# A change to a kernel

A Trainium2 kernel in Tile for eight cores. Each change is traced through the code before it is run; then its result is given, and at the end why.

## The inputs

From the reference program:

~~~python
D_MODEL = 1024
BATCH = 1
SEQ = 2048
DEPTH = 1
HEAD_DIM = 64
SB_HEADS = 8
SB_WIDTH = SB_HEADS * HEAD_DIM
DIFF_HEADS = 4
DIFF_QK_WIDTH = DIFF_HEADS * 2 * HEAD_DIM
DIFF_V_DIM = 2 * HEAD_DIM
DIFF_WIDTH = DIFF_HEADS * DIFF_V_DIM
BLOCK_Q = 128
NORM_EPS = 1e-6
SPLIT_SIZES = (SB_WIDTH, SB_WIDTH, SB_WIDTH, SB_WIDTH,
               DIFF_QK_WIDTH, DIFF_QK_WIDTH, DIFF_WIDTH, DIFF_WIDTH,
               D_MODEL, D_MODEL)
IN_COLS = sum(SPLIT_SIZES)
kernel_name = "stickbreak_diffattn_gated_hybrid"
_drawn_inputs = setup_float32
def setup_float32(seed: int = 0) -> dict:
    key = jax.random.key(0)
    ks = jax.random.split(key, 14)
    f32 = jnp.float32
    nrm = lambda k, shape, s: jax.random.normal(k, shape, f32) * s
    return {
        "x": nrm(ks[0], (BATCH, SEQ, D_MODEL), 1.0),
        "pre_norm_g": 1.0 + nrm(ks[1], (DEPTH, D_MODEL), 0.02),
        "w_in": nrm(ks[2], (DEPTH, D_MODEL, IN_COLS), D_MODEL ** -0.5),
        "b_gate": nrm(ks[3], (DEPTH, 2 * D_MODEL), 0.02),
        "lambda_q1": nrm(ks[4], (DEPTH, HEAD_DIM), 0.1),
        "lambda_k1": nrm(ks[5], (DEPTH, HEAD_DIM), 0.1),
        "lambda_q2": nrm(ks[6], (DEPTH, HEAD_DIM), 0.1),
        "lambda_k2": nrm(ks[7], (DEPTH, HEAD_DIM), 0.1),
        "subln_g": 1.0 + nrm(ks[8], (DEPTH, DIFF_V_DIM), 0.02),
        "w_o_sb": nrm(ks[9], (DEPTH, SB_WIDTH, D_MODEL), SB_WIDTH ** -0.5),
        "w_o_diff": nrm(ks[10], (DEPTH, DIFF_WIDTH, D_MODEL), DIFF_WIDTH ** -0.5),
        "w_out": nrm(ks[11], (DEPTH, D_MODEL, D_MODEL), D_MODEL ** -0.5),
        "post_norm_g": 1.0 + nrm(ks[12], (DEPTH, D_MODEL), 0.02),
    }
def setup_float32(seed=0):
    import zlib
    import numpy as np
    out = dict(_drawn_inputs(seed))
    spreads = {}
    factors = {'b_gate': 8.0,
     'lambda_k1': 3.14,
     'lambda_q2': 3.304,
     'subln_g': 4.951,
     'post_norm_g': 4.086}
    for name, (base, spread) in spreads.items():
        noise = np.random.default_rng([zlib.crc32(name.encode()), seed]).standard_normal(out[name].shape)
        drawn = base * np.exp(spread * noise) if base else spread * noise
        out[name] = __import__('jax').numpy.asarray(drawn.astype(out[name].dtype))
    for name, factor in factors.items():
        out[name] = (out[name] * factor).astype(out[name].dtype)
    return out
def setup_inputs():
    return {k: jnp.asarray(v).astype(jnp.bfloat16) for k, v in setup_float32(0).items()}
~~~

## The kernel

This version passes the check below.

~~~python
import contextlib
import itertools
from types import SimpleNamespace
import numpy as np
import concourse.bass as bass
from concourse import mybir
from concourse.libnrt import PhysicalAddress
from concourse.replica_groups import get_dma_mask_from_physical, logical_to_physical_core_id
AF = mybir.ActivationFunctionType
ALU = mybir.AluOpType
AX = mybir.AxisListType
BF = mybir.dt.bfloat16
F16 = mybir.dt.float16
F32 = mybir.dt.float32
I32 = mybir.dt.int32
GROUPS = [list(range(8))]
NEG = -30000.0
EPS = 1e-6
SAFE_BITS = int(np.float32(48.0).view(np.int32))
def input_shard_spec():
    return {}
def _const_table():
    i = np.arange(128)
    l, j = i[:, None], i[None, :]
    eye = (l == j).astype(np.float32)
    tri = (l >= j).astype(np.float32)
    shift = (l == j - 1).astype(np.float32) - eye
    carry = ((l == 127) & (j == 0)).astype(np.float32)
    last = np.broadcast_to(l == 127, (128, 128)).astype(np.float32)
    m_sb = (l < j).astype(np.float32)
    m_inc = (l <= j).astype(np.float32)
    m_dr = np.where(j > l, NEG, 0.0)
    return np.concatenate([eye, tri, shift, carry, last, m_sb, m_inc, m_dr], 1).astype(np.float16)
def _aug_table():
    pos = np.arange(2048)
    lo, hi, one, zero = pos % 128, pos // 128 * 128, np.ones(2048), np.zeros(2048)
    per_core = []
    for core in range(8):
        s = 2.0 ** (-2.0 * (core // 2 + 1))
        k = np.stack([one, s * lo, s * hi, one, one])
        q = np.stack([zero, one, one, -s * lo, -s * hi])
        per_core.append(np.concatenate([k, q], 1))
    return np.stack(per_core).astype(np.float16)
def _chunks(blocks):
    pairs = [(b, kb) for b in blocks for kb in range(b, -1, -1)]
    return [pairs[i:i + 4] for i in range(0, len(pairs), 4)]
PIECES = {1: 2, 0: 4}
CH = {1: _chunks(range(8, 16)), 0: _chunks((7, 0, 6, 1, 5, 2, 4, 3))}
def kernel(tc, ins, outs):
    nc = tc.nc
    E = mybir.EngineType
    pid = nc.sync.partition_id()
    x, w_in = ins["x"], ins["w_in"]
    out = outs[0]
    ctab = nc.inline_tensor(_const_table())
    atab = nc.inline_tensor(_aug_table())
    es = contextlib.ExitStack()
    with es:
        cst = es.enter_context(tc.sbuf_pool(name="cst", bufs=1))
        wk = es.enter_context(tc.sbuf_pool(name="wk", bufs=2))
        rowp = tc.sbuf_pool(name="rowp", bufs=1)
        rp = rowp.__enter__()
        ct = cst.tile([128, 8, 128], F16, name="ct")
        nc.scalar.dma_start(out=ct[:, 0, :], in_=ctab[:, 0:128])
        eye, tri, shift, carry, last, m_sb, m_inc, m_dr = (ct[:, i, :] for i in range(8))
        pg = cst.tile([128, 8], BF, name="pg")
        nc.scalar.dma_start(out=pg[:], in_=ins["pre_norm_g"][0, :].rearrange("(d p) -> p d", p=128))
        sg = cst.tile([128, 128], BF, name="sg")
        nc.scalar.dma_start(out=sg[:], in_=ins["subln_g"][0:1, :].to_broadcast([128, 128]))
        lamv = cst.tile([128, 4, 64], BF, name="lamv")
        xin = cst.tile([128, 2, 1024], BF, name="xin")
        for h in range(2):
            nc.sync.dma_start(out=xin[:, h, :], in_=x[0, bass.ds(pid * 128 + h * 1024, 128), :])
        wz = [rp.tile([128, 8, 512], BF, name=f"wz{i}") for i in range(2)]
        wg = [cst.tile([128, 2, 8, 512], BF, name=f"wg{i}") for i in range(2)]
        wqk = cst.tile([128, 8, 256], BF, name="wqk")
        wv = cst.tile([128, 8, 128], BF, name="wv")
        w_r = w_in[0].rearrange("(d p) c -> p d c", p=128)
        for i, c0 in enumerate((1536, 3584)):
            nc.sync.dma_start(out=wz[i][:], in_=w_r[:, :, c0:c0 + 512])
        for i, c0 in enumerate((2048, 0, 2560, 512)):
            nc.sync.dma_start(out=wqk[:, :, i * 64:i * 64 + 64], in_=w_r[:, :, bass.ds(pid * 64 + c0, 64)])
        kT = cst.tile([128, 2048], F16, name="kT")
        qT = cst.tile([128, 2048], F16, name="qT")
        kS = cst.tile([128, 2048], F16, name="kS")
        qS = cst.tile([128, 2048], F16, name="qS")
        sqt = cst.tile([128, 2, 512], BF, name="sqt")
        own = cst.tile([128, 2, 8, 128], BF, name="own")
        hTs = [cst.tile([128, 8, 8, 128], BF, name=f"hT{h}") for h in range(2)]
        eyeb = cst.tile([128, 128], BF, name="eyeb")
        nc.vector.tensor_copy(eyeb[:], eye)
        epsc = cst.tile([128, 2], F32, name="epsc")
        nc.vector.memset(epsc[:, 0:1], EPS)
        nc.vector.memset(epsc[:, 1:2], 4 * EPS)
        pgf = cst.tile([128, 8], F32, name="pgf")
        zro = cst.tile([128, 8], F32, name="zro")
        nc.vector.memset(zro[:], 0.0)
        bd = cst.tile([128, 2, 128], BF, name="bd")
        vtx = cst.tile([128, 16, 64], BF, name="vtx")
        vrx = cst.tile([128, 16, 64], BF, name="vrx")
        vs = cst.tile([128, 16, 65], F16, name="vs")
        dv = cst.tile([128, 16, 65], F16, name="dv")
        va = cst.tile([128, 16, 129], BF, name="va")
        G = cst.tile([128, 16, 17], F32, name="G")
        gT = cst.tile([128, 16, 256], F16, name="gT")
        zs = cst.tile([128, 2, 512], BF, name="zs")
        zd = cst.tile([128, 2, 4, 128], BF, name="zd")
        lam = cst.tile([128, 4], F32, name="lam")
        bg = cst.tile([128, 16], BF, name="bg")
        bgf = cst.tile([128, 16], F32, name="bgf")
        png = cst.tile([128, 1024], BF, name="png")
        mx = cst.tile([128, 8], F32, name="mx")
        mxb = cst.tile([128, 1], BF, name="mxb")
        ssl = cst.tile([128, 1], F32, name="ssl")
        with tc.psum_pool(name="pp", bufs=1, reuse_waits="tile") as pp:
            turn = itertools.cycle(("uf", "ad"))
            pj = lambda: next(turn)
            ss = cst.tile([128, 2], F32, name="ss")
            rstd = cst.tile([128, 2], F32, name="rstd")
            nc.gpsimd.tensor_copy(pgf[:], pg[:])
            nc.gpsimd.memset(sqt[:], 0.0)
            for _ in range(9):
                wm = pp.tile([128, 512], F32, name="wm", tag="b", bufs=4)
                nc.tensor.matmul(wm[:], lhsT=sqt[:, 0, 0:128], rhs=sqt[:, 0, :], start=True, stop=True)
            for h in range(2):
                sq = rp.tile([128, 1024], BF, name="sq", bufs=2)
                if h == 0:
                    nc.vector.scalar_tensor_tensor(out=sq[:], in0=xin[:, h, :], scalar=1.0, in1=xin[:, h, :], op0=ALU.mult, op1=ALU.mult, accum_out=ss[:, h:h + 1])
                else:
                    nc.scalar.activation(sq[:], xin[:, h, :], AF.Square, accum_out=ss[:, h:h + 1])
                nc.scalar.activation(rstd[:, h:h + 1], ss[:, h:h + 1], AF.Sqrt, scale=1.0 / 1024, bias=epsc[:, 0:1])
                nc.vector.reciprocal(rstd[:, h:h + 1], rstd[:, h:h + 1])
                hn = rp.tile([128, 1024], BF, name="hn", bufs=2)
                nc.vector.tensor_scalar(out=hn[:], in0=xin[:, h, :], scalar1=rstd[:, h:h + 1], scalar2=None, op0=ALU.mult)
                tp = pp.tile([128, 8, 128], BF, name="tp", tag=pj(), bufs=2)
                for d in range(8):
                    nc.tensor.transpose(tp[:, d, :], hn[:, d * 128:(d + 1) * 128], eyeb[:])
                nc.vector.tensor_tensor(out=own[:, h, 0:4], in0=tp[:, 0:4], in1=pg[:, 0:4].unsqueeze(2).to_broadcast([128, 4, 128]), op=ALU.mult)
                for d in range(4, 8):
                    nc.scalar.activation(own[:, h, d], tp[:, d], AF.Copy, scale=pgf[:, d:d + 1])
            with tc.collective(replica_groups=GROUPS, shared_outs=[t[:] for t in hTs], sems=4) as cc:
                parts = [(h, slice(d, d + 4)) for h in range(2) for d in (0, 4)]
                incs = [cc.remote_dma_broadcast_einops(hTs[h][:, :, ds], own[:, h, ds], remote_sem=sem, repeat="R p d f -> S p R d f") for (h, ds), sem in zip(parts, cc.sems)]
                for (h, ds), sem, inc in zip(parts, cc.sems, incs):
                    cc.wait_inc(sem, inc, acquire=[hTs[h][:, :, ds]])
            nc.vector.tensor_copy(wv[0:1, 0, 0:1], own[0:1, 1, 0, 0:1])
            nc.sync.dma_start(out=wv[:, :, 0:64], in_=w_r[:, :, bass.ds(pid * 64 + 1024, 64)])
            nc.sync.dma_start(out=wv[:, :, 64:128], in_=w_r[:, :, bass.ds(pid * 64 + 3072, 64)])
            nc.sync.dma_start(out=ct[:, 1:8], in_=ctab[:, 128:1024].rearrange("p (a b) -> p a b", a=7))
            aug = atab[bass.ds(pid, 1), :, :].rearrange("a r c -> (a r) c")
            nc.sync.dma_start(out=kT[64:69, :], in_=aug[:, 0:2048])
            nc.sync.dma_start(out=qT[64:69, :], in_=aug[:, 2048:4096])
            nc.sync.dma_start(out=bg[:], in_=ins["b_gate"][0, :].rearrange("(c p) -> p c", p=128))
            for i, n in enumerate(("lambda_q1", "lambda_k1", "lambda_q2", "lambda_k2")):
                nc.sync.dma_start(out=lamv[:, i, :], in_=ins[n][0:1, :].to_broadcast([128, 64]))
            nc.sync.dma_start(out=png[:], in_=ins["post_norm_g"][0:1, :].to_broadcast([128, 1024]))
            nc.gpsimd.memset(va[:, :, 128:129], 1.0)
            nc.gpsimd.memset(G[:], 1.0)
            nc.gpsimd.memset(vs[:, :, 64:65], 0.0)
            nc.gpsimd.tensor_copy(dv[:, :, 64:65], ct[:, 0, 0:1].unsqueeze(1).to_broadcast([128, 16, 1]))
            nc.gpsimd.memset(bd[:], 0.0)
            nc.gpsimd.memset(bd[0:64, 0, 0:64], 8.0)
            nc.gpsimd.memset(bd[64:128, 0, 64:128], 0.125)
            nc.gpsimd.memset(bd[:, 1, :], 1.0 / 128)
            def zproj(h, i):
                zp = pp.tile([128, 512], F32, name="zp", tag=pj(), bufs=2)
                for d in range(8):
                    nc.tensor.matmul(zp[:], lhsT=own[:, h, d, :], rhs=wz[i][:, d, :], start=d == 0, stop=d == 7)
                th = wk.tile([128, 512], F32, name="th", bufs=1)
                nc.scalar.activation(th[:], zp[:], AF.Tanh, scale=0.5)
                if i == 0:
                    nc.vector.scalar_tensor_tensor(out=zs[:, h], in0=th[:], scalar=1.0, in1=zp[:], op0=ALU.add, op1=ALU.mult)
                else:
                    nc.vector.scalar_tensor_tensor(out=th[:], in0=th[:], scalar=1.0, in1=zp[:], op0=ALU.add, op1=ALU.mult)
                    nc.vector.scalar_tensor_tensor(out=zd[:, h], in0=th[:].rearrange("p (a b) -> p a b", a=4), scalar=0.4, in1=sg[:].unsqueeze(1).to_broadcast([128, 4, 128]), op0=ALU.mult, op1=ALU.mult)
            for i in range(2):
                for h in range(2):
                    zproj(h, i)
            rowp.__exit__(None, None, None)
            spp = es.enter_context(tc.sbuf_pool(name="spp", bufs=1, reuse_waits="tile"))
            sps = {h: spp.tile([128, sum(len(c) for c in CH[h]) * 128], F16, name=f"sp{h}") for h in range(2)}
            def proj(t):
                hT, s0 = hTs[t // 2], 4 * (t % 2)
                sl = slice(t * 512, t * 512 + 512)
                pss = {}
                def mm(m, ds):
                    if m not in pss:
                        pss[m] = pp.tile([128, 4, 128], F32, name="ps", tag=pj(), bufs=2)
                    ps = pss[m]
                    for d in ds:
                        nc.tensor.matmul(ps[:], lhsT=wqk[:, d, m * 128:m * 128 + 128], rhs=hT[:, s0:s0 + 4, d, :], start=d == 0, stop=d == 7)
                def qk(m, dst, dstS, ds=range(8)):
                    mm(m, ds)
                    psf = pss[m][:].rearrange("p a b -> p (a b)")
                    sc = 0.125 if m == 0 else 1.0
                    nc.vector.tensor_scalar(out=dst[0:64, sl], in0=psf[0:64], scalar1=sc, scalar2=None, op0=ALU.mult)
                    for r in (64, 0):
                        if t < 2:
                            nc.scalar.activation(dstS[r:r + 64, sl], psf[64:128], AF.Copy, scale=sc)
                        else:
                            nc.vector.tensor_scalar(out=dstS[r:r + 64, sl], in0=psf[64:128], scalar1=sc, scalar2=None, op0=ALU.mult)
                    r0 = 64 * m
                    nc.vector.tensor_tensor(out=sqt[r0:r0 + 64, t % 2, :], in0=dst[0:64, sl], in1=dst[0:64, sl], op=ALU.mult)
                def v():
                    pv = pp.tile([128, 4, 128], F32, name="pv", tag=pj(), bufs=2)
                    for i in range(4):
                        for d in range(8):
                            nc.tensor.matmul(pv[:, i, :], lhsT=hT[:, s0 + i, d, :], rhs=wv[:, d, :], start=d == 0, stop=d == 7)
                    b = slice(4 * t, 4 * t + 4)
                    nc.vector.tensor_scalar(out=vs[:, b, 0:64], in0=pv[:, :, 0:64], scalar1=0.5, scalar2=None, op0=ALU.mult)
                    nc.vector.tensor_copy(vtx[:, b, :], pv[:, :, 64:128])
                def diff():
                    pd = pp.tile([128, 4, 64], F32, name="pd", tag=pj(), bufs=2)
                    for i in range(4):
                        b = 4 * t + i
                        nc.tensor.matmul(pd[:, i, :], lhsT=shift, rhs=vs[:, b, 0:64], start=True, stop=b == 0)
                        if b:
                            nc.tensor.matmul(pd[:, i, :], lhsT=carry, rhs=vs[:, b - 1, 0:64], start=False, stop=True)
                    nc.vector.tensor_copy(dv[:, 4 * t:4 * t + 4, 0:64], pd[:])
                def bound():
                    sqs = sqt[:, t % 2, :]
                    pb = pp.tile([128, 512], F32, name="pb", tag=pj(), bufs=2)
                    nc.tensor.matmul(pb[:], lhsT=bd[:, 0, :], rhs=sqs, start=True, stop=True)
                    nc.vector.reduce_max(mx[:, t:t + 1], pb[:], axis=AX.X)
                return [lambda **a: qk(0, qT, qS, **a), lambda **a: qk(1, kT, kS, **a), v, diff, bound, mm]
            def zbatch(cs):
                zz = [pp.tile([128, 4, 128], F32, name="z", tag="b", bufs=4) for _ in cs]
                for c in range(0, len(cs), 2):
                    for i in range(4):
                        for r, (h, ch), z in zip((0, 64), cs[c:c + 2], zz[c:c + 2]):
                            if i < len(CH[h][ch]):
                                b, kb = CH[h][ch][i]
                                nc.tensor.matmul(z[:, i, :], lhsT=kS[r:r + 64, kb * 128:kb * 128 + 128], rhs=qS[r:r + 64, b * 128:b * 128 + 128], start=True, stop=True)
                for (h, ch), z in zip(cs, zz):
                    pairs = CH[h][ch]
                    n = len(pairs)
                    nc.scalar.activation(sps[h][:, ch * 512:ch * 512 + n * 128].rearrange("p (a b) -> p a b", b=128), z[:, 0:n, :], AF.Softplus)
                    for i, (b, kb) in enumerate(pairs):
                        if b == kb:
                            blk = sps[h][:, ch * 512 + i * 128:ch * 512 + i * 128 + 128]
                            nc.gpsimd.tensor_tensor(out=blk, in0=blk, in1=m_sb, op=ALU.mult)
            pr = [proj(t) for t in range(4)]
            zc = [(h, c) for h in range(2) for c in range(len(CH[h]))]
            zb = [lambda cs=zc[i:i + 4]: zbatch(cs) for i in range(0, len(zc), 4)]
            rcv = [{lo: cst.tile([128, 8, w], F16, name=f"rcv{h}{lo}") for lo, w in ((0, 64), (64, 128))} for h in range(2)]
            block = tc.collective(replica_groups=GROUPS, shared_outs=[vrx[:]] + [rcv[1][lo][:] for lo in (0, 64)], sems=3)
            cc1 = block.__enter__()
            for t in wg:
                nc.gpsimd.tensor_copy(t[0:1, 0:2, 0, 0:1], hTs[1][0:1, 0, 0:2, 0:1])
            for i in range(4):
                nc.sync.dma_start(out=wg[i // 2][:, i % 2], in_=w_r[:, :, 4096 + 512 * i:4608 + 512 * i])
            nc.gpsimd.tensor_scalar(out=bgf[:], in0=bg[:], scalar1=0.5, scalar2=None, op0=ALU.mult)
            def weave(a, b):
                o, j = [], 0
                for i, f in enumerate(a):
                    o.append(f)
                    while j * len(a) < (i + 1) * len(b):
                        o.append(b[j])
                        j += 1
                return o
            (q0, k0, v0, d0, b0, m0), (q1, k1, v1, d1, b1, m1), (q2, k2, v2, d2, b2, _), (q3, k3, v3, d3, b3, _) = pr
            gps = []
            def early_gate(c):
                gp = pp.tile([128, 2, 128], F32, name="gpe", tag="ad", bufs=2)
                for d in range(8):
                    nc.tensor.matmul(gp[:], lhsT=wg[0][:, 0, d, c * 128:c * 128 + 128], rhs=own[:, :, d, :], start=d == 0, stop=d == 7)
                gps.append(gp)
            order = [lambda m=m, i=i: m(i, range(4)) for m in (m0, m1) for i in range(2)]
            order += [lambda f=f: f(ds=range(4, 8)) for f in (q0, k0, q1, k1)]
            def risk_bound():
                nc.vector.reduce_max(mx[:, 4:5], mx[:, 0:4], axis=AX.X)
                nc.vector.tensor_copy(mxb[:], mx[:, 4:5])
                pf = pp.tile([128, 1], F32, name="pf", tag="uf", bufs=2)
                nc.tensor.matmul(pf[:], lhsT=bd[:, 1, :], rhs=mxb[:], start=True, stop=True)
                nc.vector.tensor_copy(mx[:, 5:6], pf[:])
            order += weave([q2, k2, v0, b0], zb[:2]) + weave([q3, k3, d0, v1, b1], zb[2:4])
            order += [zb[4], v3, d1, zb[5], v2, b3, b2, zb[6], d3, d2, zb[7], lambda: early_gate(0), zb[8], risk_bound, lambda: early_gate(1)]
            with tc.manual_schedule(engines={E.PE, E.Activation, E.DVE}):
                for f in order:
                    f()
            wo = hTs[0][:].rearrange("p a b c -> p (a b c)").rearrange("p (m k d) -> p m k d", m=2, k=4)
            wout = hTs[1][:].rearrange("p a b c -> p (a b c)").rearrange("p (k d) -> p k d", k=8)
            nc.sync.dma_start(out=wo[:, 0], in_=ins["w_o_sb"][0].rearrange("(k p) d -> p k d", p=128))
            nc.sync.dma_start(out=wo[:, 1], in_=ins["w_o_diff"][0].rearrange("(k p) d -> p k d", p=128))
            nc.sync.dma_start(out=wout[:], in_=ins["w_out"][0].rearrange("(k p) d -> p k d", p=128))
            lp = wk.tile([128, 2, 64], F32, name="lp", bufs=1)
            nc.gpsimd.tensor_tensor(out=lp[:, 0, :], in0=lamv[:, 0, :], in1=lamv[:, 1, :], op=ALU.mult)
            nc.gpsimd.tensor_tensor(out=lp[:, 1, :], in0=lamv[:, 2, :], in1=lamv[:, 3, :], op=ALU.mult)
            for arm in tc.SwitchCoreId([E.Pool], n=128):
                rank, base = arm.logical % 8, arm.logical - arm.logical % 8
                me, peer = (logical_to_physical_core_id(base + r, arm.node_id_4) for r in (rank, rank ^ 1))
                dst = PhysicalAddress.from_phys(peer, node_id=arm.node_id_4)
                cc1.remote_dma(vrx[:], vtx[:], remote_sem=cc1.sems[2], pid=dst.pnc, routing_id=dst.rid, dma_engine_mask=get_dma_mask_from_physical(me, peer))
                cc1.wait_inc(cc1.sems[2], bin(get_dma_mask_from_physical(peer, me)).count("1"), acquire=[vrx[:]])
            nc.gpsimd.tensor_copy(va[:, :, 0:64], vtx[:])
            nc.gpsimd.tensor_copy(va[:, :, 64:128], vrx[:])
            risk = nc.values_load(mx[0:1, 5:6].bitcast(I32), min_val=0, max_val=2 ** 31 - 1)
            with tc.If(risk > SAFE_BITS):
                nm = spp.tile([128, 65], F16, name="nm")
                nc.vector.memset(nm[:], 0.0)
                mrow = spp.tile([128, 4], F32, name="mrow")
                for b in range(16):
                    nk = (b + 1) * 128
                    cs = list(range(0, nk, 512))
                    for c in cs:
                        n = min(512, nk - c)
                        ms = pp.tile([128, 512], F32, name="ms", tag=pj(), bufs=2)
                        nc.tensor.matmul(ms[:, 0:n], lhsT=qT[0:69, b * 128:b * 128 + 128], rhs=kT[0:69, c:c + n], start=True, stop=c != cs[-1])
                        if c == cs[-1]:
                            nc.tensor.matmul(ms[:, n - 128:n], lhsT=eye, rhs=m_dr, start=False, stop=True)
                        nc.vector.reduce_max(mrow[:, c // 512:c // 512 + 1], ms[:, 0:n], axis=AX.X)
                    nc.vector.reduce_max(nm[:, 64:65], mrow[:, 0:len(cs)], axis=AX.X)
                    pm = pp.tile([128, 128], F32, name="pm", tag=pj(), bufs=2)
                    nc.tensor.matmul(pm[0:65, :], lhsT=nm[:], rhs=eye, start=True, stop=True)
                    nc.vector.tensor_scalar(out=qT[64:65, b * 128:b * 128 + 128], in0=pm[64:65, :], scalar1=-1.0, scalar2=None, op0=ALU.mult)
            pe = pp
            snd = [{lo: src[:, lo * 8:lo * 8 + 8 * w].rearrange("p (a b) -> p a b", a=8) for lo, w in ((0, 64), (64, 128))} for src in (kS, qS)]
            accs = {}
            ads = {}
            def gate(c):
                t = {}
                def mm():
                    t[0] = pe.tile([128, 2, 128], F32, name="gp", tag="uf", bufs=2)
                    for d in range(8):
                        nc.tensor.matmul(t[0][:], lhsT=wg[c // 8][:, (c // 4) % 2, d, (c % 4) * 128:(c % 4) * 128 + 128], rhs=own[:, :, d, :], start=d == 0, stop=d == 7)
                def evac():
                    nc.scalar.activation(gT[:, c, :].rearrange("p (a b) -> p a b", a=2), t[0][:], AF.Tanh, scale=0.5, bias=bgf[:, c:c + 1])
                return mm, evac
            def sb_job(h, c):
                pairs = CH[h][c]
                n = len(pairs)
                d = {}
                def fill():
                    C = pe.tile([128, 4, 128], F32, name="C", tag="b", bufs=4)
                    nc.tensor.matmul(C[:, 0:n, :], lhsT=tri, rhs=sps[h][:, c * 512:c * 512 + n * 128], start=True, stop=True)
                    d["C"] = C
                def act():
                    P = wk.tile([128, 4, 128], F16, name="P", bufs=4)
                    nc.scalar.activation(P[:, 0:n, :], d["C"][:, 0:n, :], AF.Exp, scale=-1.0)
                    d["P"] = P
                def av():
                    for lo in range(0, n, 4):
                        part(lo, min(n, lo + 4))
                def part(lo, hi):
                    U = pe.tile([128, 4, 128], F32, name="U", tag="uf", bufs=2)
                    for i in range(lo, hi):
                        b, kb = pairs[i]
                        nc.tensor.matmul(U[:, i - lo, 0:65], lhsT=d["P"][:, i, :], rhs=dv[:, kb, :], start=True, stop=b != kb)
                        if b == kb:
                            nc.tensor.matmul(U[:, i - lo, 0:65], lhsT=last, rhs=vs[:, b, :], start=False, stop=True)
                    i = lo
                    while i < hi:
                        b, kb = pairs[i]
                        m = min(hi - i, kb + 1)
                        g0, u = b - kb, i - lo
                        Tm = wk.tile([128, 4, 64], F32, name="Tm", bufs=6)
                        if kb > 0:
                            nc.vector.tensor_tensor_scan(out=G[:, b, g0 + 1:g0 + 1 + m], data0=U[:, u:u + m, 64], data1=zro[:, 0:m], initial=G[:, b, g0:g0 + 1] if g0 else 1.0, op0=ALU.mult, op1=ALU.add)
                        nc.vector.tensor_tensor(out=Tm[:, 0:m, :], in0=U[:, u:u + m, 0:64], in1=G[:, b, g0:g0 + m].unsqueeze(2).to_broadcast([128, m, 64]), op=ALU.mult)
                        w = m
                        while w > 1:
                            k = w // 2
                            nc.gpsimd.tensor_tensor(out=Tm[:, 0:k, :], in0=Tm[:, 0:k, :], in1=Tm[:, w - k:w, :], op=ALU.add)
                            w -= k
                        res = Tm[:, 0, :]
                        done = kb + 1 == m
                        if b in accs:
                            nc.gpsimd.tensor_tensor(out=snd[h][0][:, b % 8, :] if done else res, in0=res, in1=accs[b], op=ALU.add)
                        elif done:
                            nc.gpsimd.tensor_copy(snd[h][0][:, b % 8, :], res)
                        accs[b] = res
                        i += m
                return fill, act, av
            def df_job(h, c):
                pairs = CH[h][c]
                n = len(pairs)
                d = {}
                def fill():
                    S = pe.tile([128, 4, 128], F32, name="S", tag="b", bufs=4)
                    for i, (b, kb) in enumerate(pairs):
                        nc.tensor.matmul(S[:, i, :], lhsT=kT[0:69, kb * 128:kb * 128 + 128], rhs=qT[0:69, b * 128:b * 128 + 128], start=True, stop=True)
                    d["S"] = S
                def act():
                    p = wk.tile([128, 4, 128], BF, name="p", bufs=4)
                    nc.scalar.activation(p[:, 0:n, :], d["S"][:, 0:n, :], AF.Exp)
                    for i, (b, kb) in enumerate(pairs):
                        if b == kb:
                            nc.vector.scalar_tensor_tensor(out=p[:, i, :], in0=p[:, i, :], scalar=1e38, in1=m_inc, op0=ALU.min, op1=ALU.mult)
                    d["p"] = p
                def av():
                    for i, (b, kb) in enumerate(pairs):
                        if b == kb:
                            ads[b] = pe.tile([128, 129], F32, name="ad", tag="ad", bufs=2)
                        ad = ads[b][:]
                        nc.tensor.matmul(ad, lhsT=d["p"][:, i, :], rhs=va[:, kb, :], start=b == kb, stop=kb == 0)
                        if kb == 0:
                            rl = wk.tile([128, 1], F32, name="rl", bufs=4)
                            nc.vector.reciprocal(rl[:], ad[:, 128:129])
                            nc.vector.tensor_scalar(out=snd[h][64][:, b % 8, :], in0=ad[:, 0:128], scalar1=rl[:], scalar2=None, op0=ALU.mult)
                return fill, act, av
            def exchange(cc, h):
                los = (0, 64)
                incs = [cc.remote_dma_broadcast_einops(rcv[h][lo][:], snd[h][lo], remote_sem=cc.sems[i], rearrange="R p S f -> S p R f") for i, lo in enumerate(los)]
                for i, lo in enumerate(los):
                    cc.wait_inc(cc.sems[i], incs[i], acquire=[rcv[h][lo][:]])
            al = [t.rearrange("p (r d) -> p r d", r=8) for t in (sps[1][:, 4096:12288].bitcast(BF), wg[0][:].rearrange("p a b c -> p (a b c)"))]
            def gather(cc, sems, h, fin):
                n = 1024 // PIECES[h]
                pieces = [slice(c, c + n) for c in range(0, 1024, n)]
                for arm in tc.SwitchCoreId([E.Pool], n=128):
                    rank, base = arm.logical % 8, arm.logical - arm.logical % 8
                    ph = [logical_to_physical_core_id(base + r, arm.node_id_4) for r in range(8)]
                    if rank:
                        dst = PhysicalAddress.from_phys(ph[0], node_id=arm.node_id_4)
                        m = get_dma_mask_from_physical(ph[rank], ph[0])
                        for cs, sem in zip(pieces, sems):
                            cc.remote_dma(al[h][:, rank, cs], fin[:, cs], remote_sem=sem, pid=dst.pnc, routing_id=dst.rid, dma_engine_mask=m)
                    else:
                        cc.wait_entry_barrier(synchronizes=[al[h]])
                        tot = sum(bin(get_dma_mask_from_physical(ph[r], ph[0])).count("1") for r in range(1, 8))
                        for cs, sem in zip(pieces, sems):
                            cc.wait_inc(sem, tot, acquire=[al[h][:, 1:8, cs]])
                nc.sync.dma_start(out=out[0, h * 1024:h * 1024 + 128, :], in_=fin[:])
                for cs in pieces:
                    nc.sync.dma_start(out=out[0, h * 1024 + 128:h * 1024 + 1024, cs].rearrange("(r p) d -> p r d", p=128), in_=al[h][:, 1:8, cs])
            def final(h):
                ys = {}
                oT = {}
                d = {}
                def pre_sb():
                    osb = wk.tile([128, 8, 64], BF, name="osb")
                    nc.vector.tensor_tensor(out=osb[:], in0=rcv[h][0][:], in1=zs[:, h].rearrange("p (a b) -> p a b", a=8), op=ALU.mult)
                    d[0] = osb[:].rearrange("p a b -> p (a b)")
                def pre_df(newton):
                    eng = nc.gpsimd if newton else nc.vector
                    pair = rcv[h][64][:].rearrange("p (a m) f -> p a m f", m=2)
                    dd = spp.tile([128, 4, 128], F32, name="dd", bufs=1)
                    dz = wk.tile([128, 512], F32, name="th", bufs=1)[:].rearrange("p (a b) -> p a b", a=4)
                    s4 = wk.tile([128, 2, 4], F32, name="s4")
                    r4 = wk.tile([128, 4], F32, name="r4")
                    odf = wk.tile([128, 4, 128], BF, name="odf")
                    d['r4'] = r4[:, 0:1]
                    d[1] = odf[:].rearrange("p a b -> p (a b)")
                    def sub(c):
                        nc.vector.scalar_tensor_tensor(out=dd[:, :, c:c + 64], in0=pair[:, :, 1, 64 - c:128 - c], scalar=lam[:, 3:4], in1=pair[:, :, 0, c:c + 64], op0=ALU.mult, op1=ALU.add)
                    def sqr(a):
                        d2 = wk.tile([128, 128], F32, name="d2", bufs=2)
                        if newton or a < 2:
                            nc.vector.scalar_tensor_tensor(out=d2[:], in0=dd[:, a], scalar=1.0, in1=dd[:, a], op0=ALU.mult, op1=ALU.mult, accum_out=s4[:, 0, a:a + 1])
                        else:
                            nc.scalar.activation(d2[:], dd[:, a], AF.Square, accum_out=s4[:, 0, a:a + 1])
                    def times_z():
                        eng.tensor_tensor(out=dz, in0=dd[:], in1=zd[:, h], op=ALU.mult)
                    def scale():
                        eng.tensor_tensor(out=odf[:], in0=dz, in1=r4[:].unsqueeze(2).to_broadcast([128, 4, 128]), op=ALU.mult)
                    if not newton:
                        def root():
                            nc.scalar.activation(s4[:, 1], s4[:, 0], AF.Sqrt, scale=1.0 / 128, bias=epsc[:, 0:1])
                            nc.vector.reciprocal(r4[:], s4[:, 1])
                        return [lambda: sub(0), lambda: sub(64), lambda: sqr(2), lambda: sqr(3), lambda: sqr(0), lambda: sqr(1), times_z, root, scale]
                    v, y = s4[:, 1], r4[:]
                    t = wk.tile([128, 4], F32, name="nt")
                    steps = [lambda: nc.vector.tensor_scalar(out=v, in0=s4[:, 0], scalar1=1.0 / 128, scalar2=EPS, op0=ALU.mult, op1=ALU.add),
                             lambda: nc.vector.tensor_scalar(out=y.bitcast(I32), in0=v.bitcast(I32), scalar1=-0.5, scalar2=float(0x5f3759df), op0=ALU.mult, op1=ALU.add)]
                    for _ in range(2):
                        steps += [lambda: nc.vector.tensor_tensor(out=t[:], in0=y, in1=y, op=ALU.mult),
                                  lambda: nc.vector.scalar_tensor_tensor(out=t[:], in0=t[:], scalar=-0.5, in1=v, op0=ALU.mult, op1=ALU.mult),
                                  lambda: nc.vector.scalar_tensor_tensor(out=y, in0=t[:], scalar=1.5, in1=y, op0=ALU.add, op1=ALU.mult)]
                    return [lambda: sub(0), lambda: sub(64)] + [lambda a=a: sqr(a) for a in range(4)] + [steps[0], times_z] + steps[1:] + [scale]
                def tr(m):
                    tp = pe.tile([128, 4, 128], BF, name="tp2", tag="uf", bufs=2)
                    for a in range(4):
                        nc.tensor.transpose(tp[:, a, :], d[m][:, a * 128:a * 128 + 128], eyeb[:])
                    oT[m] = wk.tile([128, 4, 128], BF, name="oT", bufs=3)
                    nc.vector.tensor_copy(oT[m][:], tp[:])
                def y(m, q):
                    if q == 0:
                        ys[m] = spp.tile([128, 8, 128], BF, name="yg", bufs=2)
                    yp = pe.tile([128, 4, 128], F32, name="y", tag="uf", bufs=2)
                    for i in range(4):
                        dcol = (4 * q + i) * 128
                        for a in range(4):
                            nc.tensor.matmul(yp[:, i, :], lhsT=wo[:, m, a, dcol:dcol + 128], rhs=oT[m][:, a, :], start=a == 0, stop=a == 3)
                    c0 = 8 * m + 4 * q
                    nc.vector.scalar_tensor_tensor(out=ys[m][:, 4 * q:4 * q + 4], in0=gT[:, c0:c0 + 4, h * 128:h * 128 + 128], scalar=1.0, in1=yp[:], op0=ALU.add, op1=ALU.mult)
                def merge(q):
                    q4 = slice(4 * q, 4 * q + 4)
                    nc.vector.tensor_tensor(out=ys[0][:, q4], in0=ys[0][:, q4], in1=ys[1][:, q4], op=ALU.add)
                ssq = wk.tile([128, 4], F32, name="ssq")
                pos, fo = [], sps[1][:, h * 2048:h * 2048 + 2048].bitcast(F32)
                def po(c):
                    p = pe.tile([128, 512], F32, name="po", tag="b", bufs=4)
                    for k in range(8):
                        nc.tensor.matmul(p[:], lhsT=ys[0][:, k, :], rhs=wout[:, k, c * 512:c * 512 + 512], start=k == 0, stop=k == 7)
                    sqo = spp.tile([128, 512], BF, name="sqo")
                    nc.scalar.activation(sqo[:], p[:], AF.Square, accum_out=ssq[:, c:c + 1])
                    if c == 0:
                        nc.vector.tensor_scalar(out=ssq[:, 2:3], in0=ssq[:, 0:1], scalar1=1.0 / 1024, scalar2=4 * EPS, op0=ALU.mult, op1=ALU.add)
                    pos.append(p)
                def fo_mul(c):
                    cs = slice(c * 512, c * 512 + 512)
                    nc.vector.tensor_tensor(out=fo[:, cs], in0=pos[c][:], in1=png[:, cs], op=ALU.mult)
                def aside(c):
                    cs = slice(c * 512, c * 512 + 512)
                    nc.scalar.activation(fo[:, cs], pos[c][:], AF.Copy)
                    nc.gpsimd.tensor_tensor(out=fo[:, cs], in0=fo[:, cs], in1=png[:, cs], op=ALU.mult)
                def scale_aside():
                    fc = spp.tile([128, 1024], BF, name="fin", bufs=2)
                    for c in range(2):
                        cs = slice(c * 512, c * 512 + 512)
                        nc.scalar.activation(fo[:, cs], fo[:, cs], AF.Copy, scale=ssq[:, 3:4])
                        nc.gpsimd.tensor_tensor(out=fc[:, cs], in0=fo[:, cs], in1=xin[:, h, cs], op=ALU.add)
                    return fc
                def rst():
                    nc.scalar.activation(ssq[:, 2:3], ssq[:, 1:2], AF.Sqrt, scale=1.0 / 1024, bias=ssq[:, 2:3])
                    nc.vector.reciprocal(ssq[:, 3:4], ssq[:, 2:3])
                def scale_out():
                    n = 1024 // PIECES[h]
                    fc = spp.tile([128, 1024], BF, name="fin", bufs=2)
                    for c in range(0, 1024, n):
                        cs = slice(c, c + n)
                        nc.vector.scalar_tensor_tensor(out=fc[:, cs], in0=fo[:, cs], scalar=ssq[:, 3:4], in1=xin[:, h, cs], op0=ALU.mult, op1=ALU.add)
                    return fc
                return SimpleNamespace(d=d, pre_sb=pre_sb, pre_df=pre_df, tr=tr, y=y, merge=merge, po=po, rst=rst, scale_out=scale_out, fo=fo_mul, aside=aside, scale_aside=scale_aside)
            def units(h, lead):
                sb = [sb_job(h, c) for c in range(len(CH[h]))]
                df = [df_job(h, c) for c in range(len(CH[h]))]
                o = []
                for i in range(len(sb) + lead):
                    if i < len(sb):
                        o.append(sb[i])
                    if i >= lead:
                        o.append(df[i - lead])
                return o
            def run(jobs, extra):
                for j in jobs[:3]:
                    j[0]()
                for i, (f, a, v) in enumerate(jobs):
                    if i + 3 < len(jobs):
                        jobs[i + 3][0]()
                    a()
                    for g in extra.get(i, ()):
                        g()
                    v()
            fs = {h: final(h) for h in range(2)}
            f, g = fs[1], fs[0]
            with tc.manual_schedule(engines={E.PE, E.Activation, E.DVE}):
                def gates(ids, step):
                    fill = {}
                    for n, i in enumerate(ids):
                        mm, evac = gate(i)
                        fill.setdefault(step * n, []).append(mm)
                        fill.setdefault(step * n + 1, []).append(evac)
                    return fill
                fill = gates(range(2, 9), 7)
                for c, gp in enumerate(gps):
                    fill.setdefault(c, []).insert(0, lambda c=c, gp=gp: nc.scalar.activation(gT[:, c, :].rearrange("p (a b) -> p a b", a=2), gp[:], AF.Tanh, scale=0.5, bias=bgf[:, c:c + 1]))
                run(units(1, 1), fill)
                exchange(cc1, 1)
                block.__exit__(None, None, None)
                for i in range(2):
                    nc.vector.reduce_sum(lam[:, i:i + 1], lp[:, i, :], axis=AX.X)
                nc.scalar.activation(lam[:, 0:2], lam[:, 0:2], AF.Exp)
                nc.vector.tensor_tensor(out=lam[:, 2:3], in0=lam[:, 1:2], in1=lam[:, 0:1], op=ALU.subtract)
                nc.vector.tensor_scalar(out=lam[:, 3:4], in0=lam[:, 2:3], scalar1=-0.2, scalar2=None, op0=ALU.add)
                fill = gates(range(9, 16), 2)
                fill.setdefault(8, []).append(f.pre_sb)
                fill.setdefault(15, []).append(lambda: f.tr(0))
                steps = f.pre_df(True)
                for i in range(len(steps)):
                    fill.setdefault(8 + i * 9 // len(steps), []).append(steps[i])
                run(units(0, 2), fill)
            with tc.manual_schedule(engines={E.PE, E.Activation, E.DVE, E.Pool}):
                with tc.collective(replica_groups=GROUPS, shared_outs=[rcv[0][lo][:] for lo in (0, 64)] + al, sems=8) as cc:
                    exchange(cc, 0)
                    nc.scalar.activation(ssl[:], f.d['r4'], AF.Sqrt)
                    f.y(0, 0)
                    f.y(0, 1)
                    f.tr(1)
                    for q in range(2):
                        f.y(1, q)
                        f.merge(q)
                    g.pre_sb()
                    for w in g.pre_df(False):
                        w()
                    f.po(0)
                    f.aside(0)
                    g.tr(0)
                    f.po(1)
                    f.rst()
                    f.aside(1)
                    fin = f.scale_aside()
                    g.y(0, 0)
                    g.tr(1)
                    g.y(0, 1)
                    for q in range(2):
                        g.y(1, q)
                        g.merge(q)
                    gather(cc, cc.sems[2:4], 1, fin)
                    g.po(0)
                    g.fo(0)
                    g.po(1)
                    g.fo(1)
                    g.rst()
                    gather(cc, cc.sems[4:8], 0, g.scale_out())
~~~

## The check

Each version is built for the chip and then run in the instruction-level simulator with its race detector on. The run must end, and the outputs must be finite and agree with the reference within bounds. A version can fail by a data race, a semaphore race, a deadlock, NaN or inf, wrong values, a read of memory that it has not written, or a refusal by the build. The simulator fills memory that was never written with NaN and refuses most reads of bytes that still belong to an earlier tile. Tile gives a tile its slot at its first write; tiles of one tag take their slots in the order in which the code first writes them, while other ready work may be reordered; a deadlock over slots is found when the kernel is built.

## Change 1, to the kernel above

~~~diff
--- before.py
+++ after.py
@@ -124,6 +124,9 @@
                 nc.tensor.matmul(wm[:], lhsT=sqt[:, 0, 0:128], rhs=sqt[:, 0, :], start=True, stop=True)
             for h in range(2):
                 sq = rp.tile([128, 1024], BF, name="sq", bufs=2)
+                if h == 0:
+                    nc.scalar.activation(rstd[:, 0:1], epsc[:, 0:1], AF.Sqrt)
+                    nc.scalar.activation(rstd[:, 1:2], rstd[:, 0:1], AF.Square)
                 if h == 0:
                     nc.vector.scalar_tensor_tensor(out=sq[:], in0=xin[:, h, :], scalar=1.0, in1=xin[:, h, :], op0=ALU.mult, op1=ALU.mult, accum_out=ss[:, h:h + 1])
                 else:
@@ -304,13 +307,13 @@
                     cs = list(range(0, nk, 512))
                     for c in cs:
                         n = min(512, nk - c)
-                        ms = pp.tile([128, 512], F32, name="ms", tag=pj(), bufs=2)
+                        ms = pp.tile([128, 512], F32, name="ms", tag="b", bufs=4)
                         nc.tensor.matmul(ms[:, 0:n], lhsT=qT[0:69, b * 128:b * 128 + 128], rhs=kT[0:69, c:c + n], start=True, stop=c != cs[-1])
                         if c == cs[-1]:
                             nc.tensor.matmul(ms[:, n - 128:n], lhsT=eye, rhs=m_dr, start=False, stop=True)
                         nc.vector.reduce_max(mrow[:, c // 512:c // 512 + 1], ms[:, 0:n], axis=AX.X)
                     nc.vector.reduce_max(nm[:, 64:65], mrow[:, 0:len(cs)], axis=AX.X)
-                    pm = pp.tile([128, 128], F32, name="pm", tag=pj(), bufs=2)
+                    pm = pp.tile([128, 128], F32, name="pm", tag="b", bufs=4)
                     nc.tensor.matmul(pm[0:65, :], lhsT=nm[:], rhs=eye, start=True, stop=True)
                     nc.vector.tensor_scalar(out=qT[64:65, b * 128:b * 128 + 128], in0=pm[64:65, :], scalar1=-1.0, scalar2=None, op0=ALU.mult)
             pe = pp
@@ -535,10 +538,12 @@
             def run(jobs, extra):
                 for j in jobs[:3]:
                     j[0]()
+                jobs[0][1]()
                 for i, (f, a, v) in enumerate(jobs):
                     if i + 3 < len(jobs):
                         jobs[i + 3][0]()
-                    a()
+                    if i + 1 < len(jobs):
+                        jobs[i + 1][1]()
                     for g in extra.get(i, ()):
                         g()
                     v()
~~~

### Trace

1. Inventory.
 - Hunk 1: two ACT activations at h == 0. `epsc[:, 0:1]` goes to `rstd[:, 0:1]` by Sqrt, then `rstd[:, 0:1]` goes to `rstd[:, 1:2]` by Square.
 - Hunk 2: `ms` and `pm` inside `tc.If(risk > SAFE_BITS)` leave `tag=pj()` (uf/ad, 2 slots each) for tag "b" with 4 slots.
 - Hunk 3: `run` calls `jobs[0][1]()` before the loop and `jobs[i + 1][1]()` in trip i, so each act is issued one trip earlier. It touches tags "b", `P`, `p` and the ACT and DVE order.

2. Hunk 1: who writes `epsc[:, 0:1]` first? `nc.vector.memset(epsc[:, 0:1], EPS)` stands earlier, so the Sqrt waits on a tracked write. It leaves 1e-3 in column 0, and the Square leaves 1e-6 in column 1. Both are finite. The operands are fp32 in SBUF, [128,1], legal for ScalarE.

3. Does a dummy value survive into the norm? For h=0, `nc.scalar.activation(rstd[:, h:h + 1], ss..., AF.Sqrt` overwrites column 0 after the Square has read it. For h=1 the same line overwrites column 1. The reciprocals come after those writes. These overlaps are on declared tile ranges, so Tile orders them. No dummy remains.

4. Hunk 2, shape and space. `ms` is 512 fp32 = 2 KiB, one bank, and `pm` is 512 B. Tag "b" already has 4 slots of one bank (z, wm, C, S, po). The banks are 4 + 2 + 2 = 8, unchanged. `pj()` has no later call after the If, so its rotation does not shift anything else.

5. Hunk 2, slots. The preceding users are the z tiles of `zb[8]`, released by their Softplus, which needs nothing from the If. At b=0 there is one `ms` and one `pm`. At b=7 there are two `ms` and a `pm`. At b=15, nk=2048, there are four `ms` and a `pm`: the fifth tile needs the first `ms` back, and its `reduce_max` is issued before `pm`. Each `ms` is released by a DVE read inside the branch. The accumulation into `ms[:, n - 128:n]` still follows its own start=True matmul in the same bank.

6. Can the If hold up what it needs? The `gpe` tiles occupy both "ad" slots until their Tanh in the second manual block. With hunk 3 the ACT order there is act 0, act 1, evac of gps[0], act 2, evac of gps[1]. `units(1, 1)` gives sb0, sb1, df0, so act 2 is the Exp of df0, whose S reads `qT[0:69, ...]`, and row 64 is written in the If. Had `ms` still asked for "ad", the If would wait on evac 1, which is behind act 2, which waits on the If. The tag "b" line cuts this: nothing in the branch now takes an "ad" or "uf" slot. C tiles come after `ms` in tag order, and `ms` needs only z to be free.

7. Hunk 3, first trips. Fills 0, 1, 2 are followed by act 0. Trip 0: fill 3 takes the fourth slot, act 1, extras, av 0. Trip 1: fill 4 needs slot 0, released by act 0, already issued. Trip 10: fill 13 needs the slot of fill 9, read by act 9, which was issued in trip 8. The last trip has `i + 1 < len(jobs)` false, and its act was issued one trip before. Every `d["C"]` or `d["S"]` exists before its act, since fills lead to i+3.

8. `P` and `p` have bufs=4. When act i+1 is issued, av i is pending, so in code order at most two exponentials are live across both tags. A reused `P` belongs to the fourth earlier sb job, whose av is already issued. No shortage.

9. Does the DVE order make a cycle? The diagonal `scalar_tensor_tensor(out=p[:, i, :]...` of job i+1 now precedes the DVE work of av i. It waits on Exp i+1, which waits on fill i+1, placed on PE before av i. U of av i waits for earlier DVE reads. All edges point backward.

10. The "uf" tag: gp (mm, trip 0), U0, U1. U1 needs the gp slot or the U0 slot; gp's is freed by evac in trip 1 behind act 2, whose fill is already earlier on PE. In the second run, gate mm at trip 14, evac at 15 behind act 16, then `f.tr(0)`: fill 16 was issued in trip 13. This closes too. For "ad", av of df0 in trip 2 wants the slot of gps[0], evacuated in trip 0.

11. Accumulator order: `accs`, `ads`, G and `snd` are written only in av, whose sequence is unchanged. `pre_sb` and the exchange stay between the same avs; the remote side waits only for the first run's avs, so no cross-core cycle appears.

12. Weighing: no fault was found. The riskiest new access is act 2 ahead of the evacuation of gps[1], closed by `tag="b", bufs=4` on `ms` and `pm`. A remaining doubt is how the builder orders slots around the If. The forecast is a pass.

Verdict before the run: it passes the check (chance of passing: 89 in 100).

### Result

The version passed the check.

## Why change 1 passed

A near version deadlocked:

~~~text
concourse.bass_interp.DeadlockException: Deadlock detected!
Tile pm_1158 (needed by I-1149, BassTileConditionalBlock from kernel.py::301) is waiting for a slot of tag 'ad' of pool 'pp' (bufs=2); only 1 of that tag's slots is held (by gpe_860), but this control-flow block can't start until as many are free as its body uses.
If the tiles on a line above must be live at the same time, raise bufs= for their tag or give some of them another tag.
Core 0, ins I-1362, InstMatmult from kernel.py::384 deadlocked waiting for instruction I-1242, InstTensorScalarPtr from kernel.py::318 to complete in instruction I-1362
[cut]
~~~

From that version to this one:

~~~diff
--- before.py
+++ after.py
@@ -308,5 +308,5 @@
                     for c in cs:
                         n = min(512, nk - c)
-                        ms = pp.tile([128, 512], F32, name="ms", tag=pj(), bufs=2)
+                        ms = pp.tile([128, 512], F32, name="ms", tag="b", bufs=4)
                         nc.tensor.matmul(ms[:, 0:n], lhsT=qT[0:69, b * 128:b * 128 + 128], rhs=kT[0:69, c:c + n], start=True, stop=c != cs[-1])
                         if c == cs[-1]:
@@ -314,5 +314,5 @@
                         nc.vector.reduce_max(mrow[:, c // 512:c // 512 + 1], ms[:, 0:n], axis=AX.X)
                     nc.vector.reduce_max(nm[:, 64:65], mrow[:, 0:len(cs)], axis=AX.X)
-                    pm = pp.tile([128, 128], F32, name="pm", tag=pj(), bufs=2)
+                    pm = pp.tile([128, 128], F32, name="pm", tag="b", bufs=4)
                     nc.tensor.matmul(pm[0:65, :], lhsT=nm[:], rhs=eye, start=True, stop=True)
                     nc.vector.tensor_scalar(out=qT[64:65, b * 128:b * 128 + 128], in0=pm[64:65, :], scalar1=-1.0, scalar2=None, op0=ALU.mult)
~~~

The easiest place to break is the slots of the PSUM pool around `tc.If(risk > SAFE_BITS)`. `run` now issues the act of job i+1 in trip i, so ACT runs act 2, the Exp of df0, before the Tanh that frees the second `gpe` tile of tag "ad". Act 2 reads S, whose matmul reads `qT[0:69, ...]`, and row 64 is written inside the If.

In the near version `ms` and `pm` took `tag=pj()`, hence "uf" and "ad". The message gives the deciding rule: the block cannot start until as many slots are free as its body uses. One "ad" slot was held by `gpe_860`. I-1362, likely the first S matmul, waited for I-1242, the `qT[64:65, ...]` write. The likely rest, read from the code: S waits on the If, the If on the `gpe` slot, its Tanh on act 2, and act 2 on S.

In the passing version `tag="b", bufs=4` on both tiles cuts this. The preceding "b" tiles are z, freed by Softplus with no need of the If, and the C and S tiles follow the block. In the base kernel `run` issued act 1, then that Tanh, then act 2, so `pj()` was safe there.

On a chip. No chip run of this version is shown, and a pass in the simulator leaves that open.

The trace in hindsight. The forecast was right, by step 6, which predicted the near version's cycle.
Step 10: "gate mm at trip 14, evac at 15 behind act 16" is false. `gates(range(9, 16), 2)` holds seven gates, so the last mm is in trip 12 and its evac in trip 13, behind act 14, whose fill went out in trip 11.
Step 5: "the z tiles of zb[8]" covers only two slots: 34 chunks in fours leave two for `zb[8]`, and `zb[7]` supplies the other two. All are freed by Softplus.
Step 11: "written only in av" is false: `nc.gpsimd.memset(G[:], 1.0)` writes G, and `snd` views kS and qS, which `qk` writes.
Step 12's doubt about slots around the If is settled for this build.

To carry over. When a change issues work earlier on an engine, check each conditional block in Tile: every slot taken by a tile first written in its body must become free without an instruction queued behind a reader of that block's output.
